# Feed-forward tail: new PSUM banks for the last gate/up block, later reload of the residual, and a reordered hand-over into the down projection

A Trainium2 kernel in raw Bass, reviewed for correctness before it was run.

## The reference

~~~python
import jax, jax.numpy as jnp
from jax import lax
import numpy as np
D_MODEL = 1024
BATCH = 1
SEQ = 512
DEPTH = 1
CHUNK = 64
Q_BLOCK = 128
N_BRANCH = 3
ATTN_HEADS = 8
ATTN_HEAD_DIM = 64
ATTN_WIDTH = ATTN_HEADS * ATTN_HEAD_DIM
POOL_WINDOWS = (2, 4, 8, 16)
POOL_GROUPS = 4
POOL_WIDTH = 512
POOL_GROUP_DIM = POOL_WIDTH // POOL_GROUPS
CONV_WIDTH = 512
CONV_K = 3
FFN_HIDDEN = -(-(8 * D_MODEL) // (3 * 256)) * 256
RMS_EPS = 1e-6
NEG_INF = -1e30
IN_SPLITS = (ATTN_WIDTH, ATTN_WIDTH, ATTN_WIDTH, ATTN_HEADS, POOL_WIDTH,
             CONV_WIDTH, CONV_WIDTH, CONV_WIDTH, N_BRANCH * D_MODEL)
IN_COLS = sum(IN_SPLITS)
IN_SPLIT_POINTS = tuple(int(p) for p in np.cumsum(IN_SPLITS)[:-1])
kernel_name = "hybrid_fox_pool_shortconv_gated_block"
def rms_norm(x, g):
    xf = x.astype(jnp.float32)
    y = xf * lax.rsqrt(jnp.mean(xf * xf, axis=-1, keepdims=True) + RMS_EPS)
    return (y * g.astype(jnp.float32)).astype(x.dtype)
def forgetting_attention(q, k, v, f_logit, b_f):
    B, S, H, Dh = q.shape
    log_f = jax.nn.log_sigmoid((f_logit + b_f).astype(jnp.float32))
    F = jnp.cumsum(log_f, axis=1)
    F_k = F.transpose(0, 2, 1)
    nblk = S // Q_BLOCK
    q_blocks = q.reshape(B, nblk, Q_BLOCK, H, Dh).swapaxes(0, 1)
    F_q_blocks = F.reshape(B, nblk, Q_BLOCK, H).swapaxes(0, 1)
    q_pos_blocks = jnp.arange(S, dtype=jnp.int32).reshape(nblk, Q_BLOCK)
    k_pos = jnp.arange(S, dtype=jnp.int32)
    scale = Dh ** -0.5
    def one_block(args):
        q_i, F_q_i, pos_i = args
        logits = jnp.einsum('bqhd,bkhd->bhqk', q_i, k).astype(jnp.float32) * scale
        decay = F_q_i.transpose(0, 2, 1)[..., :, None] - F_k[..., None, :]
        mask = k_pos[None, :] <= pos_i[:, None]
        logits = jnp.where(mask, logits + decay, NEG_INF)
        p = jax.nn.softmax(logits, axis=-1)
        return jnp.einsum('bhqk,bkhd->bqhd', p.astype(v.dtype), v)
    out = lax.map(one_block, (q_blocks, F_q_blocks, q_pos_blocks))
    return out.swapaxes(0, 1).reshape(B, S, H * Dh)
def multiscale_pool(u, pool_w, pool_scale):
    B, S, C = u.shape
    uf = u.astype(jnp.float32)
    c0 = jnp.pad(jnp.cumsum(uf, axis=1), ((0, 0), (1, 0), (0, 0)))
    n_avail = jnp.arange(1, S + 1, dtype=jnp.float32)[:, None]
    outs = []
    for g, w in enumerate(POOL_WINDOWS):
        sl = slice(g * POOL_GROUP_DIM, (g + 1) * POOL_GROUP_DIM)
        cg = c0[..., sl]
        lag = jnp.pad(cg, ((0, 0), (w, 0), (0, 0)))[:, :S + 1]
        mean = (cg - lag)[:, 1:] / jnp.minimum(n_avail, float(w))
        outs.append(mean - uf[..., sl])
    d = jnp.stack(outs, axis=2).astype(u.dtype)
    y = jnp.einsum('bsgc,gcd->bsgd', d, pool_w).reshape(B, S, C)
    return y * pool_scale
def short_gated_conv(v, gate_b, gate_c, conv_w):
    C = v.shape[-1]
    z = gate_c * v
    y = lax.conv_general_dilated(z, conv_w[:, None, :], window_strides=(1,),
                                 padding=[(CONV_K - 1, 0)],
                                 dimension_numbers=('NWC', 'WIO', 'NWC'),
                                 feature_group_count=C)
    return gate_b * y
def setup_inputs(seed: int = 0) -> dict:
    key = jax.random.key(seed)
    ks = jax.random.split(key, 18)
    f32 = jnp.float32
    def nrm(k, shape, fan_in):
        return jax.random.normal(k, shape, f32) * (fan_in ** -0.5)
    return {
        "x": jax.random.normal(ks[0], (BATCH, SEQ, D_MODEL), f32),
        "attn_norm": 1.0 + 0.05 * jax.random.normal(ks[1], (DEPTH, D_MODEL), f32),
        "w_in": nrm(ks[2], (DEPTH, D_MODEL, IN_COLS), D_MODEL),
        "b_forget": jax.random.uniform(ks[3], (DEPTH, ATTN_HEADS), f32, 1.0, 4.0),
        "b_gate": 0.1 * jax.random.normal(ks[4], (DEPTH, N_BRANCH * D_MODEL), f32),
        "w_proj_attn": nrm(ks[5], (DEPTH, ATTN_WIDTH, D_MODEL), ATTN_WIDTH),
        "pool_w": nrm(ks[6], (DEPTH, POOL_GROUPS, POOL_GROUP_DIM, POOL_GROUP_DIM), POOL_GROUP_DIM),
        "pool_scale": 1.0 + 0.1 * jax.random.normal(ks[7], (DEPTH, POOL_WIDTH), f32),
        "w_proj_pool": nrm(ks[8], (DEPTH, POOL_WIDTH, D_MODEL), POOL_WIDTH),
        "conv_w": nrm(ks[9], (DEPTH, CONV_K, CONV_WIDTH), CONV_K),
        "w_proj_conv": nrm(ks[10], (DEPTH, CONV_WIDTH, D_MODEL), CONV_WIDTH),
        "w_out": nrm(ks[11], (DEPTH, D_MODEL, D_MODEL), D_MODEL),
        "ffn_norm": 1.0 + 0.05 * jax.random.normal(ks[12], (DEPTH, D_MODEL), f32),
        "w_gate_up": nrm(ks[13], (DEPTH, D_MODEL, 2 * FFN_HIDDEN), D_MODEL),
        "w_down": nrm(ks[14], (DEPTH, FFN_HIDDEN, D_MODEL), FFN_HIDDEN),
        "final_norm": 1.0 + 0.05 * jax.random.normal(ks[15], (D_MODEL,), f32),
    }
def reference(x, attn_norm, w_in, b_forget, b_gate, w_proj_attn, pool_w, pool_scale,
              w_proj_pool, conv_w, w_proj_conv, w_out, ffn_norm, w_gate_up, w_down,
              final_norm):
    B, S, D = x.shape
    for l in range(DEPTH):
        h = rms_norm(x, attn_norm[l])
        proj = h @ w_in[l]
        q, k, v, f_logit, u, cv, cb, cc, g = jnp.split(proj, IN_SPLIT_POINTS, axis=-1)
        heads = (B, S, ATTN_HEADS, ATTN_HEAD_DIM)
        y_a = forgetting_attention(q.reshape(heads), k.reshape(heads), v.reshape(heads),
                                   f_logit, b_forget[l]) @ w_proj_attn[l]
        y_b = multiscale_pool(u, pool_w[l], pool_scale[l]) @ w_proj_pool[l]
        y_c = short_gated_conv(cv, cb, cc, conv_w[l]) @ w_proj_conv[l]
        gates = jax.nn.sigmoid(g + b_gate[l]).reshape(B, S, N_BRANCH, D)
        mixed = gates[..., 0, :] * y_a + gates[..., 1, :] * y_b + gates[..., 2, :] * y_c
        x = x + mixed @ w_out[l]
        h = rms_norm(x, ffn_norm[l])
        a, b = jnp.split(h @ w_gate_up[l], 2, axis=-1)
        x = x + (jax.nn.silu(a) * b) @ w_down[l]
    return rms_norm(x, final_norm)
_drawn_inputs = setup_inputs
def setup_inputs(seed=0):
    import zlib
    import numpy as np
    out = dict(_drawn_inputs(seed))
    spreads = {}
    factors = {}
    for name, (base, spread) in spreads.items():
        noise = np.random.default_rng([zlib.crc32(name.encode()), seed]).standard_normal(out[name].shape)
        drawn = base * np.exp(spread * noise) if base else spread * noise
        out[name] = __import__('jax').numpy.asarray(drawn.astype(out[name].dtype))
    for name, factor in factors.items():
        out[name] = (out[name] * factor).astype(out[name].dtype)
    return out
~~~

## The kernel before

This version passed the check below.

Parts that the change does not touch are left out, as marked.

~~~python
from contextlib import ExitStack
import concourse.bass as bass
from concourse import mybir
ALU = mybir.AluOpType
ACT = mybir.ActivationFunctionType
F32 = mybir.dt.float32
F32R = mybir.dt.float32r
I32 = mybir.dt.int32
AX_X = mybir.AxisListType.X
P = 128
SLOTS = 3
UB = 8
EPS = 1e-6
NEG_INF = -1e30
STAGES = [("norm", 1, 0), ("front", 1, 9), ("pair", 4, 5), ("mix", 1, 6), ("rounds", 1, 90),
          ("out", 1, 8),
          ("ffn_first", 1, 2), ("ffn_head", 1, 6), ("turns", 1, 119),
          ("ffn_last", 1, 2), ("down", 1, 77)]
ROUNDS = [(0, 2)] + [(i, br) for i in range(1, 4) for br in range(3)]
PER_ROUND = 9
PARTS, LOADS = PER_ROUND * len(ROUNDS), 3 * len(ROUNDS)
LATER = ("out", "ffn_first", "ffn_head", "turns")
TURNS = range(4, 21)
PER_TURN = 7
TURN_LOADS = 2 * len(TURNS)
LAST_STAGES = ("ffn_last", "down")
RAISED = {
    "free0": dict(front=1, pair=2, mix=1, out=2, ffn_first=1, ffn_head=1),
    "free1": dict(front=1, pair=2, mix=1, out=2, ffn_first=1, ffn_head=1),
    "free2": dict(front=1, pair=1, mix=1, out=2, ffn_head=1, ffn_last=1),
    "free3": dict(front=1, pair=5, mix=1, out=2, ffn_head=1, ffn_last=1),
    "free4": dict(front=2, pair=4, mix=2, out=2, ffn_head=1),
    "free5": dict(front=3, pair=4, mix=1, out=2, ffn_head=1),
    "free6": dict(front=2, pair=4, mix=1, out=2, ffn_first=1),
    "free7": dict(norm=1, front=2, pair=1, out=2),
    "full0": dict(norm=2, out=2, down=1), "full1": dict(norm=2, out=2),
    "full2": dict(norm=2, out=2, down=3),
    "full3": dict(norm=2, pair=5, out=1, down=1),
    "full4": dict(pair=4, out=2, down=2),
    "full5": dict(front=2, pair=4, out=2, down=1),
    "full6": dict(front=1, pair=4, out=2, ffn_first=1, down=2),
    "full7": dict(norm=1, front=1, pair=1, out=1),
    "op_hi": dict(norm=16, front=8, pair=14, rounds=8, out=8),
    "op_lo": dict(front=4, pair=3, rounds=8),
    "scalar_tile": dict(norm=4, front=3, out=8, ffn_first=1, ffn_head=1, down=4),
    "vector_tile": dict(norm=4, front=2, pair=1, ffn_first=1, down=4),
    "row_max": dict(pair=2), "exp_done": dict(pair=2), "probs": dict(pair=2),
    "v_lo_part": dict(pair=2),
    "vector_step": dict(norm=9, front=23, pair=13, mix=6, ffn_first=3, ffn_head=5, turns=10, ffn_last=1,
                        down=3),
}
def stage_of(name):
    first = 0
    for s, times, units in STAGES:
        if s == name:
            return first, units
# ... lines 57 to 76 left out
def hybrid_block(nc, x, attn_norm, w_in, b_forget, b_gate, w_proj_attn, pool_w, pool_scale,
# ... lines 78 to 80 left out
    S, D = x.shape
    H = b_forget.shape[1]
    AW = w_proj_attn.shape[1]
    HD = AW // H
    FH = w_down.shape[1]
    TB, DB, WB, FB = S // P, D // P, AW // P, FH // P
    POOL_WINDOWS = (2, 4, 8, 16)
    PAD = max(POOL_WINDOWS)
    SCALE = float(HD) ** -0.5
# ... lines 90 to 92 left out
    COL_Q, COL_K, COL_V, COL_F = 0, AW, 2 * AW, 3 * AW
    COL_U = COL_F + H
    COL_CV, COL_CB, COL_CC = COL_U + AW, COL_U + 2 * AW, COL_U + 3 * AW
    COL_G = COL_U + 4 * AW
    V_ATTN, V_FFN, V_GATE = 0, DB, 2 * DB
    V_SCALE = V_GATE + 3 * DB
    V_CONV = V_SCALE + WB
    N_VECS = V_CONV + conv_k * WB
    with ExitStack() as ctx:
        def sb(name, shape, dt=F32):
            return ctx.enter_context(nc.sbuf_tensor(name, shape, dt))
        def sem(name):
            return ctx.enter_context(nc.semaphore(name))
# ... lines 106 to 114 left out
        OPERANDS_AT = 16512
        COLS = (DB + FB) * 2 * S + S
# ... lines 117 to 123 left out
        TAIL = 2 * DB * S + 6 * WB * S + 2 * DB * S
# ... lines 125 to 130 left out
        WIDE_AT = 2 * DB * S + 3 * 9 * 2 * P
        wide = nc.alloc_sbuf_tensor_at("wide", [P, DB * S], F32, offset=OPERANDS_AT + 4 * WIDE_AT)
        x2_kept = nc.dram_tensor("x2_kept", [S, D], F32, kind="Internal").ap()
        diag_r = nc.alloc_sbuf_tensor_at("diag_r", [P, 2 * S], F32R, offset=OPERANDS_AT + 4 * (COLS + S))
        WORK_AT = OPERANDS_AT + 4 * (COLS + 2 * DB * S + 9 * UB * P)
# ... lines 136 to 153 left out
        H_HI, H_LO = opnd(0, DB)
        BR = [opnd(2 * DB * S + 2 * WB * S * b, WB) for b in range(3)]
# ... lines 156 to 158 left out
        PT_AT = [0, 4 * P, 7 * P, 9 * P]
        PT_COLS = 11 * P
        PT = [(T0 + 8 * S + 2 * PT_COLS * a, T0 + 8 * S + 2 * PT_COLS * a + PT_COLS)
              for a in range(2)]
        DF = [(PT[0][0] + S * j, PT[0][0] + S * (j + 1)) for j in (0, 2)]
        PW_HI, PW_LO = PT[0][0] + 4 * S, PT[0][0] + 5 * S
        MX_HI, MX_LO = opnd(T0, DB)
        HID = 2 * DB * S
        VECS_AT, WARM = S - P, 20
        VALUE_UNITS = 4
        POOL_IN = ((0, 1), (1, 1), (2, 1), (3, 1))
        F_UNIT, F_BANK, F_USE = 8, 4, 2
        PAIR, V_BANK = S // 2, 4
        POOL_MAP = ((5, 2, 1), (6, 2, 1), (7, 2, 1), (5, 3, 2))
# ... lines 173 to 229 left out
        CV, CB, CY, PV_LO, PV = 1, 2, 3, 4, 5
        HALF = D // 2
        ACC = 4
        PARTS_AT, ROUNDS_AT = stage_of("rounds")[0], stage_of("rounds")[0] % SLOTS
        B11, B21, PRJ_A, T2, T1, T3, B22, PRJ_B, T4 = range(PER_ROUND)
        SUM2, SUM3, SUM4, SUM1 = range(4)
        TRIO = ((0, 1, 2), (4, 5, 6))
        YIELDS = (3, 7)
# ... lines 238 to 249 left out
        PLACES = 8
        FOURTH = 2
        TURNS_AT, TURN_SLOT = stage_of("turns")[0], stage_of("turns")[0] % SLOTS
        F11, F21, F2, F1, F3, F22, F4 = range(PER_TURN)
        TRIO2 = ((4, 5, 6), (7, 0, 1))
        GATES_AT, UPS_AT = (3, 5), (4, 0)
        TILES = {v: TURNS[v - 1] // 2 for v in range(1, len(TURNS)) if TURNS[v - 1] % 2}
        SUMMED = list(TILES.values()) + [0, 1, 10]
        LAST_TURN, LAST_UNITS = len(TURNS) - 1, stage_of("ffn_last")[1]
        def turn_part(v, j):
            return TURNS_AT + PER_TURN * v + j
        def place(v, j):
# ... lines 262 to 280 left out
        JUNK_OUT, JUNK, FG = 5, 2, 4
# ... lines 282 to 285 left out
        F_LOW, F_COLS, F_ROWS = 32, 40, ((0, 0), (1, 0), (0, 2), (1, 2))
        vec_rows = work[0:N_VECS, PAD + 5 * S:PAD + 5 * S + P]
        pw_raw = big_y[:, 0:4 * P]
        L_AT = [0, 3 * P, 6 * P, 9 * P]
        L_COLS = 13 * P
        F_AT = 2 * L_COLS
        f_hi, f_lo = [big_y[r:r + H, F_AT:F_AT + S] for r in (0, F_LOW)]
        RSTD, DIAG = big_y[:, 0:S], big_y[:, S:2 * S]
        TW = 2 * P
        S4_, S2_, S3_, S1_, A11, A21, A12, A22 = 0, 1, 2, 3, 4, 5, 7, 8
        TILE = 9 * TW
        R = FB // 2
        RING = 3 * SLOTS
        NU = stage_of("down")[0]
        U_2, U_3, U_4 = NU + 2 * R, NU + 5 * R, NU + 6 * R
        AB, DB_, FB_, EB = (2, 3), (6, 7), (4, 5), (0, 1)
        SPARE, SPARE_AT = 2 * SLOTS, 2 * DB * S - D
        ROWS4 = [(r,) for r in range(4)] + [(r, r + 1) for r in range(4, R - 1, 2)] + [(R - 1,)]
        LATE, LAST = 5, R - 2
        ROWS3 = [(0,)] + [(r, r + 1) for r in range(1, R, 2)]
        QUARTER = HALF // 2
        PIECES = [[(0, HALF)], [(0, HALF)], [(0, HALF)], [(0, QUARTER), (QUARTER, HALF)]]
        LAST_BANKS = AB
        SS_OUT, SS_DOWN, SS_LAST = 48, 56, 20
        SS_SUM, MINUS_HALF = 26, 60
        def down_raw(k, half, n=1):
            if k == SPARE:
                return early_32[:, SPARE_AT + half * HALF:SPARE_AT + (half + n) * HALF]
            return raw[:, k % SLOTS, half * HALF:(half + n) * HALF]
# ... lines 315 to 320 left out
        banks = [ctx.enter_context(nc.psum_tensor(f"bank{b}", [P, S], F32)) for b in range(8)]
# ... lines 322 to 363 left out
        turn_summed, turn_kept = sem("turn_summed"), sem("turn_kept")
        turn_posted, turn_gates, turn_hid = sem("turn_posted"), sem("turn_gates"), sem("turn_hid")
        def landed_down(k):
            if k == SPARE:
                return spare_in, 32
            before = (NU - PARTS + LOADS - PER_TURN * len(TURNS) + TURN_LOADS) // SLOTS * 32
            for q in range(k % SLOTS, k + 1, SLOTS):
                before += {SPARE: 0, 2 * R: 16}.get(q, 32)
            return landed[k % SLOTS], before
        def wait_full(eng, b, stage, i, k):
# ... lines 374 to 380 left out
        def _(sp):
            def load(stage, i, j, halves, width=P):
                n, s = unit(stage, i, j)
                if stage == "out" and j < SLOTS:
# ... lines 385 to 387 left out
                    sp.sem_inc(loads_begun, 1)
                elif stage == "ffn_last":
                    s = last_slot(j)
                    turn_raw_read(j)
# ... lines 392 to 401 left out
            def turn_raw_read(m):
                v, part, sums = ((-2, F22, 3), (-1, F21, 4), (-1, F22, 3))[m]
                v += len(TURNS)
                sp.wait_ge(w_lo, turn_part(v, part) + 1)
                sp.wait_ge(turn_summed, 4 * v + sums)
            def columns(w, col):
# ... lines 408 to 493 left out
            for v, block in enumerate(TURNS):
                for n, halves in enumerate(gate_up_columns(block)):
                    if 2 * v + n < SLOTS:
                        sp.wait_ge(w_lo, TURNS_AT - SLOTS + 2 * v + n + 1)
                    elif n == 0:
                        sp.wait_ge(w_lo, turn_part(v - 2, F22) + 1)
                        sp.wait_ge(turn_summed, 4 * (v - 2) + 3)
                    else:
                        sp.wait_ge(w_lo, turn_part(v - 1, F21) + 1)
                        sp.wait_ge(turn_summed, 4 * (v - 1) + 4)
                    s, _ = turn_load(v, n)
                    sp.sem_inc(loads_begun, 1)
                    for src, at in halves:
                        sp.dma_start(raw[:, s, at * P:(at + 4) * P].rearrange(
                            "p (k c) -> p k c", c=P), src.rearrange("(k p) c -> p k c", p=P)
                                     ).then_inc(landed[s], 16)
            for n, c in enumerate(gate_up_columns(TURNS[-1] + 1)):
                load("ffn_last", 0, n, c)
            def load_down(k, blocks):
                signal = spare_in if k == SPARE else landed[k % SLOTS]
                for at, (row, c) in enumerate(blocks):
                    sp.dma_start(down_raw(k, at),
                                 w_down[row * P:(row + 1) * P, c * HALF:(c + 1) * HALF]
                                 ).then_inc(signal, 16)
            for r in range(R):
                if r == SPARE:
                    sp.wait_ge(used, NU)
                elif r == SPARE + SLOTS:
                    sp.wait_ge(w_lo, NU + 2 * (SPARE - SLOTS) + 2)
                elif r < SLOTS - LAST_UNITS:
                    turn_raw_read(LAST_UNITS + r)
                else:
                    sp.wait_ge(w_lo, NU - SLOTS + r + 1 if r < SLOTS else NU + 2 * (r - SLOTS) + 2)
                sp.sem_inc(loads_begun, 1)
                load_down(r, [(2 * r, 1), (2 * r, 0)])
                if r == SLOTS - 1:
                    sp.wait_ge(used, turn_part(LAST_TURN, F22) + 1)
                if SLOTS - 1 <= r < SLOTS - 1 + TB:
                    t = r - SLOTS + 1
                    sp.dma_start(big_x[:, t * D:(t + 1) * D], x2_kept[t * P:(t + 1) * P, :]
                                 ).then_inc(x2_back, 16)
            for r in range(R):
                sp.wait_ge(w_lo, U_2 + 3 * (r - SLOTS) + 3 if r >= SLOTS
                           else NU + 2 * (R + r - SLOTS) + 2)
                sp.sem_inc(loads_begun, 1)
                load_down(R + r, [(2 * r, 0), (2 * r + 1, 0)])
            for q, rows in enumerate(ROWS3):
                if q < SLOTS:
                    sp.wait_ge(w_lo, U_2 + 3 * (R + q - SLOTS) + 3)
                else:
                    sp.wait_ge(w_lo, U_3 + ROWS3[q - SLOTS][-1] + 1)
                    sp.wait_ge(summed, 3 * R + ROWS3[q - SLOTS][-1] + 1)
                sp.sem_inc(loads_begun, 1)
                load_down(2 * R + q, [(2 * r + 1, 1) for r in rows])
            sp.wait_ge(used, U_2 + 6)
            sp.dma_start(final_g, final_norm.rearrange("(a d) -> a d", a=1).to_broadcast([P, D])
                         ).then_inc(final_g_in, 16)
            n = 0
            for t in range(TB):
                for lo, hi in PIECES[t]:
                    n += 1
                    for c, scaled in ((0, out_left), (1, out_right)):
                        if t < TB - 1 or c == 1:
                            sp.wait_ge(scaled, n)
                            sp.dma_start(out[t * P:(t + 1) * P, c * HALF + lo:c * HALF + hi],
                                         sent(t, c)[:, lo:hi]).then_inc(stored, 16)
# ... lines 560 to 612 left out
        def _(pe):
# ... lines 614 to 812 left out
            TOK = S // 2
# ... lines 814 to 928 left out
                if j == 4:
                    turn_x1(0)
            def x1_part(j, c):
                s = unit("ffn_first", 0, j)[1]
                if c == 0:
                    unit_ready("ffn_first", 0, j)
                    begin(j, "ffn_first", 0, 1)
                def split(k):
                    wait_free(pe, k, "out", 0, 2)
                mm = product(j, s, [(k, k) for k in range(4 * c, 4 * c + 4)], H_HI, H_LO,
                             c == 0, c == 1, ready=split)
                if c == 1:
                    mm.then_inc(used, 1)
            x1_part(0, 0)
            turn_x1(1)
            x1_part(1, 0)
            x1_part(0, 1)
            x1_part(1, 1)
            pe.wait_ge(vector_tile, count("vector_tile", "ffn_first", 0, 1))
            begin(6, "ffn_first", 0, 1)
            pe.wait_ge(diag_lo, 1)
            nc.tensor.matmul(banks[6][:], ones_r[:], diag_r[:, 0:S], start=True, stop=False)
            nc.tensor.matmul(banks[6][:], ones_r[:], diag_r[:, S:2 * S], start=False, stop=True
                             ).then_inc(full[6], 1)
            def gate_up(stage, i, j):
                a = (2 * j + 2) % 6
                k = j // 3 + 1
                whole(a, stage, i, 2 * j, k, H_HI, H_LO)
                whole(a + 1, stage, i, 2 * j + 1, k, H_HI, H_LO)
            IN_PAIRS = (0, 4, 1, 5, 2, 6, 3, 7)
            def unit_in_pairs(b, j, k, before, signal):
                s = unit_ready("ffn_head", 0, j)
                begin(b, "ffn_head", 0, k)
                for n in range(4):
                    if before:
                        pe.wait_ge(again_lo, n + 1)
                    mm = product(b, s, [(c, c) for c in IN_PAIRS[2 * n:2 * n + 2]], H_HI, H_LO,
                                 n == 0, n == 3)
                    if signal and n < 3:
                        mm.then_inc(h_used, 1)
                mm.then_inc(used, 1)
            whole(2, "ffn_head", 0, 0, 1, H_HI, H_LO)
            unit_in_pairs(3, 1, 1, False, True)
            unit_in_pairs(4, 2, 1, True, False)
            whole(5, "ffn_head", 0, 3, 1, H_HI, H_LO)
            gate_up("ffn_head", 0, 2)
            def turn_product(v, j, b, x, first):
                pe.wait_ge(w_lo, turn_part(v, j) + 1)
                to = banks[b][:, 0:TOK]
                wh, wl = turn_at(whi, v, j), turn_at(wlo, v, j)
                for k in range(4):
# ... lines 980 to 993 left out
            for v in range(len(TURNS)):
                a, b, d = TRIO2[v % 2]
                if v == 0:
                    for x in (a, b):
                        wait_free(pe, x, "ffn_head", 0, 1)
                    wait_free(pe, d, "ffn_first", 0, 1)
                elif v == 1:
                    wait_free(pe, a, "out", 0, 2)
                    for x in (b, d):
                        wait_free(pe, x, "ffn_head", 0, 1)
                else:
                    pe.wait_ge(turn_gates, 2 * (v - 2) + 2)
                    pe.wait_ge(turn_posted, 4 * (v - 2) + 4)
                turn_product(v, F11, a, rows_of(0, 0), True)
                turn_product(v, F21, b, rows_of(4, 0), True)
                if v == 0:
                    pe.wait_ge(sums_lo_done, 8)
                pe.wait_ge(turn_kept, 3 * v + 1)
                turn_product(v, F2, a, turn_sums_of(SUM2), False)
                turn_product(v, F1, d, turn_sums_of(SUM1), True)
                pe.wait_ge(turn_kept, 3 * v + 2)
                turn_product(v, F3, a, turn_sums_of(SUM3), False)
                pe.wait_ge(turn_posted, 4 * v + 1)
                turn_product(v, F22, b, turn_sums_of(SUM4), True)
                pe.wait_ge(turn_kept, 3 * v + 3)
                turn_product(v, F4, a, rows_of(4, 1), False)
            gate_up("ffn_last", 0, 0)
            pe.wait_ge(turn_gates, 2 * len(TURNS))
            pe.wait_ge(turn_posted, 4 * len(TURNS))
            def times(b, high, low, u, m, first, last, onto=False, piece=(0, HALF)):
                h, l = high[:, m * P:(m + 1) * P], low[:, m * P:(m + 1) * P]
                wh, wl = [ring_part(w, u)[:, piece[0]:piece[1]] for w in (whi, wlo)]
                to = banks[b][:, piece[0]:piece[1]]
                nc.tensor.matmul(to, h, wh, start=first, stop=False, skip_group_check=onto)
                nc.tensor.matmul(to, h, wl, start=False, stop=False, skip_group_check=onto)
                return nc.tensor.matmul(to, l, wh, start=False, stop=last, skip_group_check=onto)
            def both(pair, high, low, u, r, adds=None, onto=False, raises=1):
                pe.wait_ge(w_lo, u + 1)
                for m in range(2):
                    if r == 0 and not onto:
                        begin(pair[m], "down", 0, 1)
                    if r == 0 and onto:
                        pe.wait_ge(added, adds + m)
                    mm = times(pair[m], high, low, u, m, r == 0 and not onto, r == R - 1, onto)
                    if r == R - 1 and m == 0:
                        mm.then_inc(full[pair[m]], 1)
                if raises:
                    mm.then_inc(used, raises)
            for r in range(R):
                pe.wait_ge(hid_lo, SUMMED.index(r) + 1)
                both(AB, hid(r, A11 + 2), hid(r, A11), NU + 2 * r, r)
                both(DB_, hid(r, S1_ + 2), hid(r, S1_), NU + 2 * r + 1, r)
# ... lines 1046 to 1074 left out
        def _(act):
            def split_hi(stage, i, j):
                n, s = unit(stage, i, j)
                from_slot = last_slot(j) if stage == "ffn_last" else s
                act.wait_ge(landed[from_slot], 32 * loads_before(stage, i, j))
                if stage == "out" and j < SLOTS:
                    act.wait_ge(used, weight_part(len(ROUNDS) - 1, (T1, B22, T4)[j]) + 1)
                elif stage == "ffn_last":
                    act.wait_ge(used, turn_part(LAST_TURN, (F1, F22, F4)[j]) + 1)
                elif not (stage == "front" and n < SLOTS):
                    act.wait_ge(used, n - SLOTS + 1)
# ... lines 1086 to 1250 left out
            TOK = S // 2
# ... lines 1252 to 1344 left out
            split_hi("out", 0, 6)
            split_hi("out", 0, 7)
            for m in range(4):
                x1_hi(m)
            split_hi("out", 0, 8)
            split_hi("out", 0, 9)
            for t in range(TB):
                squares("out", range(4, 8), JUNK_OUT, SS_OUT + 4, t, 4 + t)
            split_hi("out", 0, 10)
            for m in range(4, 8):
                x1_hi(m)
            def parts_hi(u, src, n=1):
                if u < NU + 2 * (SLOTS - LAST_UNITS):
                    act.wait_ge(used, NU - LAST_UNITS)
                elif u < NU + 2 * SLOTS:
                    act.wait_ge(used, NU - SLOTS + (u - NU) // 2 + 1)
                else:
                    act.wait_ge(used, max(NU, u + n - RING))
                nc.scalar.copy(ring_part(whi, u, n), src).then_inc(w_hi, n)
            def down_hi(r):
                act.wait_ge(*landed_down(r))
                parts_hi(NU + 2 * r, down_raw(r, 0))
                act.wait_ge(summed, r + 1)
                parts_hi(NU + 2 * r + 1, chain(r))
            def silu(stage, j):
                a = (2 * j + 2) % 6
                wait_unit(act, stage, 0, 2 * j)
                nc.scalar.activation(wk(SG), banks[a][:], ACT.Silu).then_inc(free[a], 1)
            def hidden_hi(r):
                act.wait_ge(hid_sums, SUMMED.index(r) + 1)
                nc.scalar.copy(hid(r, S1_ + 2, 2), hid_32(r, S1_, 2)).then_inc(hid_hi, 1)
            nc.scalar.preload_act_table(ACT.Silu)
            nc.scalar.copy(ones_r[:], ones[:, 0:P])
            act.wait_ge(root_parts, 1)
            for t in range(TB):
                ins = nc.scalar.activation(diag_r[:, S + t * P:S + (t + 1) * P], ident[:], ACT.Copy,
                                           scale=root_lo[:, t:t + 1])
            ins.then_inc(diag_lo, 1)
            split_hi("ffn_first", 0, 3)
            split_hi("ffn_first", 0, 4)
            wait_full(act, 6, "ffn_first", 0, 1)
            nc.scalar.copy(RSTD, banks[6][:]).then_inc(free[6], 1)
            def second_hi(r):
                act.wait_ge(used, NU + 2 * r + 2 if r >= 2 else NU - LAST_UNITS)
                act.wait_ge(hid_lo, SUMMED.index(r) + 1)
                nc.scalar.copy(high2(r, S4_, 3), hid_32(r, S4_, 3)).then_inc(hid2_hi, 1)
            wait_free(act, 0, "ffn_first", 0, 1)
            tile(wk(SG), wk(A1), ACT.Silu)
            split_hi("ffn_head", 0, 3)
            def high_again(kk):
                act.wait_ge(wide_scaled, kk + 1)
# ... lines 1396 to 1418 left out
            def turn_hi(v, j, src, n=1):
                for q in range(j, j + n):
# ... lines 1421 to 1423 left out
                    else:
                        act.wait_ge(used, turn_part(at // PLACES, min(at % PLACES, F4)) + 1)
                nc.scalar.copy(turn_at(whi, v, j, n), src).then_inc(w_hi, n)
            def turn_raw_hi(v, j, x):
# ... lines 1428 to 1433 left out
            def turn_keep(v, j, to):
                act.wait_ge(used, turn_part(v, j) + 1)
                nc.scalar.copy(to, banks[TRIO2[v % 2][0]][:, 0:TOK]).then_inc(turn_kept, 1)
            def left(at):
# ... lines 1438 to 1440 left out
            def turn_last_gate(v):
                act.wait_ge(used, turn_part(v, F4) + 1)
                nc.scalar.activation(right(GATES_AT[v % 2]), banks[TRIO2[v % 2][0]][:, 0:TOK],
                                     ACT.Silu).then_inc(turn_gates, 1)
            turn_raw_hi(0, F11, 0)
            wait_free(act, 5, "ffn_head", 0, 1)
            silu("ffn_head", 2)
            first_sums_hi(0)
            for v in range(len(TURNS)):
# ... lines 1450 to 1457 left out
                act.wait_ge(turn_summed, 4 * v + 4)
                turn_hi(v, F4, turn_sum(2))
                turn_keep(v, F2, left(u))
                act.wait_ge(turn_posted, 4 * v + 1)
                nc.scalar.activation(left(g), left(g), ACT.Silu).then_inc(turn_gates, 1)
                if v in TILES:
                    hidden_hi(TILES[v])
                if v + 1 < len(TURNS):
                    turn_raw_hi(v + 1, F11, 0)
                else:
                    split_hi("ffn_last", 0, 0)
                turn_keep(v, F3, right(u))
                if v + 1 < len(TURNS):
                    first_sums_hi(v + 1)
                else:
                    split_hi("ffn_last", 0, 1)
            turn_last_gate(len(TURNS) - 1)
            hidden_hi(0)
            hidden_hi(1)
            down_hi(0)
            wait_free(act, 1, "ffn_head", 0, 1)
            silu("ffn_last", 0)
            down_hi(1)
            second_hi(0)
            second_hi(1)
            hidden_hi(R - 1)
            down_hi(2)
            def third_hi(r):
                act.wait_ge(used, U_2 + 3 * r + 3)
                nc.scalar.copy(hid(r, A12 - 2, 2), hid_32(r, A12, 2)).then_inc(hid3_hi, 1)
            nc.scalar.preload_act_table_set("natural_log_exp_and_others")
            for r in range(3, R):
                down_hi(r)
                if r >= 5:
                    second_hi(r - 3)
            for r in range(R):
                u, s = U_2 + 3 * r, (R + r) % SLOTS
                act.wait_ge(summed, R + 2 * r + 1)
                parts_hi(u, raw[:, s, 0:2 * HALF], 2)
                act.wait_ge(summed, R + 2 * r + 2)
                parts_hi(u + 2, chain(r))
                if r < 3:
                    second_hi(R - 3 + r)
                if r >= 3:
                    third_hi(r - 3)
            def left_square(t, adds):
                act.wait_ge(added, adds)
                act.wait_ge(scalar_tile, count("scalar_tile", "down", 0, t))
                tile(wk(JUNK), tok(big_x, t, 0), ACT.Square,
                     accum_out=stat[:, SS_DOWN + t:SS_DOWN + t + 1])
            for q, rows in enumerate(ROWS3):
                s = (2 * R + q) % SLOTS
# ... lines 1510 to 1553 left out
        def _(dve):
# ... lines 1555 to 1567 left out
            def split_lo(stage, i, j):
                n, s = unit(stage, i, j)
                from_slot = last_slot(j) if stage == "ffn_last" else s
                dve.wait_ge(w_hi, n + 1)
                nc.vector.tensor_tensor(wlo[:, s, :], raw[:, from_slot, :],
# ... lines 1573 to 1797 left out
            TOK = S // 2
# ... lines 1799 to 2012 left out
            ins.then_inc(vector_tile, 1)
            def parts_lo(u, src, n=1):
                dve.wait_ge(w_hi, u + n)
                nc.vector.tensor_tensor(ring_part(wlo, u, n), src, ring_part(whi, u, n).bitcast(F32),
                                        ALU.subtract).then_inc(w_lo, n)
            def first_sum(r):
                dve.wait_ge(*landed_down(r))
                if r == 3:
                    dve.wait_ge(used, NU)
                nc.vector.tensor_tensor(chain(r), down_raw(r, 0), down_raw(r, 1),
                                        ALU.add).then_inc(summed, 1)
            def gate_rows(stage, j):
                a = 0 if stage == "ffn_first" else 2
                wait_unit(dve, stage, 0, j)
                nc.vector.tensor_tensor(wk(A1), banks[a][:], RSTD, ALU.mult).then_inc(free[a], 1)
            def up_rows(stage, j):
                a = 0 if stage == "ffn_first" else 2
                wait_unit(dve, stage, 0, j + 1)
                nc.vector.tensor_tensor(wk(B1), banks[a + 1][:], RSTD, ALU.mult
                                        ).then_inc(free[a + 1], 1)
            def gate_times_up(stage, k, slot):
                dve.wait_ge(scalar_tile, count("scalar_tile", stage, 0, k))
                wait_free(dve, 1 if stage == "ffn_first" else 3, stage, 0, 1)
                step(nc.vector.tensor_tensor(hid_32(0, slot, 2), wk(SG), wk(B1), ALU.mult))
            def scaled(stage, j, block, sums=True):
                a, k = (2 * j + 2) % 6, j // 3 + 1
                wait_free(dve, a, stage, 0, k)
                wait_unit(dve, stage, 0, 2 * j + 1)
                nc.vector.tensor_tensor(hid_32(block // 2, A12 if block % 2 else A11, 2), wk(SG),
                                        banks[a + 1][:], ALU.mult).then_inc(free[a + 1], 1)
                if block % 2 and sums:
                    wait_free(dve, a + 1, stage, 0, k)
                    hid_sum(block // 2)
            def hid_sum(r):
                whole_tile = hid_32(r, 0, 9)
                nc.vector.tensor_tensor(
                    pair_of(hid_32(r, S3_, 2)), two(whole_tile[:, A11 * TW:], A22 - A11),
                    hid_32(r, A21).unsqueeze(1).to_broadcast([P, 2, TW]), ALU.subtract
                    ).then_inc(hid_sums, 1)
                dve.wait_ge(hid_sums, SUMMED.index(r) + 1)
                step(nc.vector.scalar_tensor_tensor(
                    out=hid_32(r, S2_), in0=hid_32(r, S1_), scalar=-1.0, in1=hid_32(r, A11),
                    op0=ALU.mult, op1=ALU.subtract))
                nc.vector.scalar_tensor_tensor(
                    out=hid_32(r, S4_), in0=hid_32(r, A12), scalar=-1.0, in1=hid_32(r, S2_),
                    op0=ALU.mult, op1=ALU.subtract)
            def hid_low(r):
                dve.wait_ge(hid_hi, SUMMED.index(r) + 1)
                nc.vector.tensor_tensor(hid(r, S1_, 2), hid_32(r, S1_, 2), hid(r, S1_ + 2, 2).bitcast(F32),
                                        ALU.subtract).then_inc(hid_lo, 1)
            def down_lo(r):
# ... lines 2064 to 2118 left out
            split_lo("ffn_head", 0, 5)
            scaled("ffn_head", 1, 2)
            dve.wait_ge(x2_away, 16 * TB)
            wide_sums_lo(0)
            def turn_sums(v):
# ... lines 2124 to 2127 left out
                if v > 0:
                    dve.wait_ge(w_lo, turn_part(v - 1, F1) + 1)
                nc.vector.tensor_tensor(turn_sum(1), b11, b12, ALU.add).then_inc(turn_summed, 1)
                nc.vector.tensor_tensor(b12, b12, b22, ALU.add).then_inc(turn_summed, 1)
# ... lines 2132 to 2134 left out
            def turn_last_sum(v):
                dve.wait_ge(turn_summed, 4 * v + 3)
                if v > 0:
                    dve.wait_ge(w_lo, turn_part(v - 1, F4) + 1)
                nc.vector.tensor_tensor(turn_sum(2), turn_sum(0), turn_raw(v, 0, 1), ALU.add
                                        ).then_inc(turn_summed, 1)
            def turn_lo(v, j, src, n=1):
                dve.wait_ge(w_hi, turn_part(v, j) + n)
                nc.vector.tensor_tensor(turn_at(wlo, v, j, n), src,
                                        turn_at(whi, v, j, n).bitcast(F32), ALU.subtract
                                        ).then_inc(w_lo, n)
            def turn_post(v, n, after, bank, at, half):
                to = work[:, at * S + half * TOK:at * S + (half + 1) * TOK]
                dve.wait_ge(turn_kept, 3 * v + after)
                nc.vector.tensor_tensor(to, banks[TRIO2[v % 2][bank]][:, 0:TOK], to, ALU.add
                                        ).then_inc(turn_posted, 1)
            def turn_hidden(v):
                block = TURNS[v]
                dve.wait_ge(turn_gates, 2 * v + 2)
                dve.wait_ge(turn_posted, 4 * v + 4)
                nc.vector.scalar_tensor_tensor(
                    out=hid_32(block // 2, A12 if block % 2 else A11, 2), in0=wk(UPS_AT[v % 2]),
# ... lines 2157 to 2162 left out
            turn_lo(0, F2, turn_sum(0, 2), 2)
            scaled("ffn_head", 2, 3, False)
            enter("turns")
            for v, block in enumerate(TURNS):
# ... lines 2167 to 2170 left out
                turn_lo(v, F3, turn_raw(v, 1, 0, 2), 2)
                dve.wait_ge(used, turn_part(v, F21) + 1)
                turn_post(v, 1, 1, 1, g, 0)
                turn_lo(v, F4, turn_sum(2))
                if v in TILES:
                    dve.wait_ge(turn_hid, v)
                    hid_sum(TILES[v])
                if not last:
                    turn_sums(v + 1)
                    turn_lo(v + 1, F11, turn_raw(v + 1, 0, 0, 2), 2)
                    turn_last_sum(v + 1)
                dve.wait_ge(used, turn_part(v, F1) + 1)
                turn_post(v, 2, 2, 2, u, 0)
                if last:
                    split_lo("ffn_last", 0, 0)
                turn_post(v, 3, 3, 2, u, 1)
                if not last:
                    turn_lo(v + 1, F2, turn_sum(0, 2), 2)
                else:
                    split_lo("ffn_last", 0, 1)
                    hid_sum(0)
                    wait_free(dve, 1, "ffn_head", 0, 1)
                    hid_sum(1)
                dve.wait_ge(used, turn_part(v, F22) + 1)
                dve.wait_ge(turn_posted, 4 * v + 2)
                turn_post(v, 4, 3, 1, u, 0)
                if v in TILES:
                    hid_low(TILES[v])
            turn_hidden(len(TURNS) - 1)
            def second_lo(r):
                dve.wait_ge(hid2_hi, r + 1)
                nc.vector.tensor_tensor(hid(r, S4_, 3), hid_32(r, S4_, 3), high2(r, S4_, 3).bitcast(F32),
                                        ALU.subtract).then_inc(hid2_lo, 1)
            enter("ffn_last")
            hid_low(0)
            hid_low(1)
            first_sum(0)
            down_lo(0)
            first_sum(1)
            first_sum(2)
            down_lo(1)
            second_lo(0)
            scaled("ffn_last", 0, 21)
            second_lo(1)
            down_lo(2)
            hid_low(R - 1)
            def third_lo(r):
                dve.wait_ge(hid3_hi, r + 1)
                nc.vector.tensor_tensor(hid(r, A12, 2), hid_32(r, A12, 2), hid(r, A12 - 2, 2).bitcast(F32),
                                        ALU.subtract).then_inc(hid3_lo, 1)
            def second_sums(r):
                k = R + r
                s = k % SLOTS
                dve.wait_ge(*landed_down(k))
                b12, b22 = raw[:, s, 0:HALF], raw[:, s, HALF:2 * HALF]
                nc.vector.tensor_tensor(b12, b12, b22, ALU.add).then_inc(summed, 1)
                nc.vector.tensor_tensor(chain(r), chain(r), b22, ALU.add).then_inc(summed, 1)
            def third_sum(q):
                rows, s = ROWS3[q], (2 * R + q) % SLOTS
                both = chain(rows[0], len(rows))
                nc.vector.tensor_tensor(both, both, raw[:, s, 0:len(rows) * HALF], ALU.add
                                        ).then_inc(summed, len(rows))
            def third_low(q):
                rows, s = ROWS3[q], (2 * R + q) % SLOTS
                for at, n in in_one(U_3 + rows[0], len(rows)):
                    parts_lo(U_3 + rows[at], raw[:, s, at * HALF:(at + n) * HALF], n)
            def fourth_low(n):
                rows = ROWS4[n]
                for at, n in in_one(U_4 + rows[0], len(rows)):
                    parts_lo(U_4 + rows[at], chain(rows[at], n), n)
            def add_to(t, c, what, sign, after=None):
# ... lines 2242 to 2384 left out
_INS = ["x", "attn_norm", "w_in", "b_forget", "b_gate", "w_proj_attn", "pool_w", "pool_scale",
        "w_proj_pool", "conv_w", "w_proj_conv", "w_out", "ffn_norm", "w_gate_up", "w_down",
        "final_norm"]
def kernel(**inputs):
# ... lines 2389 to 2394 left out
    for name in _INS:
        a = _np.ascontiguousarray(inputs[name])
        arrays[f"in_{name}_dram"] = a
        args.append(nc.dram_tensor(f"in_{name}_dram", a.shape, _mybir.dt.from_np(a.dtype),
                                   kind="ExternalInput").ap())
    shape = inputs["x"].shape
    args.append(nc.dram_tensor("out_0_dram", shape, F32, kind="ExternalOutput").ap())
# ... lines 2402 to 2405 left out
~~~

## The change

The last gate/up block moves from banks 2 and 3 to banks 0 and 1, so the down projection can start in its first pair `AB = (2, 3)` without waiting for that block's SiLU and product to be read out. The `RAISED` table and the bank formulas follow the move, and PE waits for turn 15 to leave banks 0 and 1. The reload of `x2_kept` moves behind the spare load of `w_down`, keeping those transfers away from the first down weights. On ACT and DVE the weight split of down row 2 is placed ahead of the Strassen-style sums of the last hidden tile, so PE gets weights sooner.

~~~diff
--- before.py
+++ after.py
@@ -24,12 +24,12 @@
 PER_TURN = 7
 TURN_LOADS = 2 * len(TURNS)
 LAST_STAGES = ("ffn_last", "down")
 RAISED = {
-    "free0": dict(front=1, pair=2, mix=1, out=2, ffn_first=1, ffn_head=1),
-    "free1": dict(front=1, pair=2, mix=1, out=2, ffn_first=1, ffn_head=1),
-    "free2": dict(front=1, pair=1, mix=1, out=2, ffn_head=1, ffn_last=1),
-    "free3": dict(front=1, pair=5, mix=1, out=2, ffn_head=1, ffn_last=1),
+    "free0": dict(front=1, pair=2, mix=1, out=2, ffn_first=1, ffn_head=1, ffn_last=1),
+    "free1": dict(front=1, pair=2, mix=1, out=2, ffn_first=1, ffn_head=1, ffn_last=1),
+    "free2": dict(front=1, pair=1, mix=1, out=2, ffn_head=1),
+    "free3": dict(front=1, pair=5, mix=1, out=2, ffn_head=1),
     "free4": dict(front=2, pair=4, mix=2, out=2, ffn_head=1),
     "free5": dict(front=3, pair=4, mix=1, out=2, ffn_head=1),
     "free6": dict(front=2, pair=4, mix=1, out=2, ffn_first=1),
     "free7": dict(norm=1, front=2, pair=1, out=2),
@@ -525,12 +525,10 @@
                 else:
                     sp.wait_ge(w_lo, NU - SLOTS + r + 1 if r < SLOTS else NU + 2 * (r - SLOTS) + 2)
                 sp.sem_inc(loads_begun, 1)
                 load_down(r, [(2 * r, 1), (2 * r, 0)])
-                if r == SLOTS - 1:
-                    sp.wait_ge(used, turn_part(LAST_TURN, F22) + 1)
-                if SLOTS - 1 <= r < SLOTS - 1 + TB:
-                    t = r - SLOTS + 1
+                if SPARE <= r < SPARE + TB:
+                    t = r - SPARE
                     sp.dma_start(big_x[:, t * D:(t + 1) * D], x2_kept[t * P:(t + 1) * P, :]
                                  ).then_inc(x2_back, 16)
             for r in range(R):
                 sp.wait_ge(w_lo, U_2 + 3 * (r - SLOTS) + 3 if r >= SLOTS
@@ -950,9 +948,9 @@
             nc.tensor.matmul(banks[6][:], ones_r[:], diag_r[:, 0:S], start=True, stop=False)
             nc.tensor.matmul(banks[6][:], ones_r[:], diag_r[:, S:2 * S], start=False, stop=True
                              ).then_inc(full[6], 1)
             def gate_up(stage, i, j):
-                a = (2 * j + 2) % 6
+                a = (2 * j + 2) % 6 if stage == "ffn_head" else 0
                 k = j // 3 + 1
                 whole(a, stage, i, 2 * j, k, H_HI, H_LO)
                 whole(a + 1, stage, i, 2 * j + 1, k, H_HI, H_LO)
             IN_PAIRS = (0, 4, 1, 5, 2, 6, 3, 7)
@@ -1016,8 +1014,10 @@
                 pe.wait_ge(turn_posted, 4 * v + 1)
                 turn_product(v, F22, b, turn_sums_of(SUM4), True)
                 pe.wait_ge(turn_kept, 3 * v + 3)
                 turn_product(v, F4, a, rows_of(4, 1), False)
+            pe.wait_ge(turn_gates, 2 * LAST_TURN)
+            pe.wait_ge(turn_posted, 4 * LAST_TURN)
             gate_up("ffn_last", 0, 0)
             pe.wait_ge(turn_gates, 2 * len(TURNS))
             pe.wait_ge(turn_posted, 4 * len(TURNS))
             def times(b, high, low, u, m, first, last, onto=False, piece=(0, HALF)):
@@ -1366,9 +1366,9 @@
                 parts_hi(NU + 2 * r, down_raw(r, 0))
                 act.wait_ge(summed, r + 1)
                 parts_hi(NU + 2 * r + 1, chain(r))
             def silu(stage, j):
-                a = (2 * j + 2) % 6
+                a = (2 * j + 2) % 6 if stage == "ffn_head" else 0
                 wait_unit(act, stage, 0, 2 * j)
                 nc.scalar.activation(wk(SG), banks[a][:], ACT.Silu).then_inc(free[a], 1)
             def hidden_hi(r):
                 act.wait_ge(hid_sums, SUMMED.index(r) + 1)
@@ -1479,10 +1479,10 @@
             silu("ffn_last", 0)
             down_hi(1)
             second_hi(0)
             second_hi(1)
+            down_hi(2)
             hidden_hi(R - 1)
-            down_hi(2)
             def third_hi(r):
                 act.wait_ge(used, U_2 + 3 * r + 3)
                 nc.scalar.copy(hid(r, A12 - 2, 2), hid_32(r, A12, 2)).then_inc(hid3_hi, 1)
             nc.scalar.preload_act_table_set("natural_log_exp_and_others")
@@ -2034,9 +2034,9 @@
                 dve.wait_ge(scalar_tile, count("scalar_tile", stage, 0, k))
                 wait_free(dve, 1 if stage == "ffn_first" else 3, stage, 0, 1)
                 step(nc.vector.tensor_tensor(hid_32(0, slot, 2), wk(SG), wk(B1), ALU.mult))
             def scaled(stage, j, block, sums=True):
-                a, k = (2 * j + 2) % 6, j // 3 + 1
+                a, k = (2 * j + 2) % 6 if stage == "ffn_head" else 0, j // 3 + 1
                 wait_free(dve, a, stage, 0, k)
                 wait_unit(dve, stage, 0, 2 * j + 1)
                 nc.vector.tensor_tensor(hid_32(block // 2, A12 if block % 2 else A11, 2), wk(SG),
                                         banks[a + 1][:], ALU.mult).then_inc(free[a + 1], 1)
@@ -2209,11 +2209,12 @@
             first_sum(1)
             first_sum(2)
             down_lo(1)
             second_lo(0)
-            scaled("ffn_last", 0, 21)
             second_lo(1)
+            scaled("ffn_last", 0, 21, False)
             down_lo(2)
+            hid_sum(R - 1)
             hid_low(R - 1)
             def third_lo(r):
                 dve.wait_ge(hid3_hi, r + 1)
                 nc.vector.tensor_tensor(hid(r, A12, 2), hid_32(r, A12, 2), hid(r, A12 - 2, 2).bitcast(F32),
~~~

## The check

The check is the build for the chip, then a run in the instruction-level simulator with its race detector on. The run must end, and the outputs must be finite and agree with the reference within bounds. The ways it can end:

A. it passes
B. a data race: two accesses to the same memory (SBUF, PSUM or DRAM) that nothing orders, a PSUM bank conflict among them
C. a semaphore race: a wait that different increments can meet, or an increment or clear that is not ordered with a wait and can change what the wait sees
D. deadlock or hang: instructions wait on each other for ever, whether the build finds the cycle, the simulator stops, or the run times out
E. NaN or inf turns up in an output or on the way
F. wrong values: finite, but they differ from the reference by more than the check allows
G. a read of memory that was never written or still holds another tile's data, or an access out of bounds
H. the build refuses the kernel: no space, an operand or instruction that the hardware rules do not allow, or a check of the builder such as low-precision accumulation
I. the chip stops the program with an error

## The review, before the run

**Banks 0 and 1 (safe).** `TURNS` has 17 entries. Turn 15 uses (7, 0, 1) and turn 16 uses (4, 5, 6). The new waits are `turn_gates` ≥ 2·16 = 32 and `turn_posted` ≥ 4·16 = 64. These are the totals after turn 15, so all reads of banks 0 and 1 are finished. ACT and DVE reach those values without needing the `ffn_last` products. The later waits for 34 and 68 still protect banks 4 to 6 for the down phase.

**`free` counts (safe).** `silu` raises `free[0]` and `scaled` raises `free[1]` once each in `ffn_last`. `RAISED` moves exactly these from free2/free3 to free0/free1. Counts for earlier stages do not change, so `wait_free(act, 1, "ffn_head", 0, 1)` keeps its value. PE, ACT and DVE all choose `a = 0` for `ffn_last`.

**x2 reload (safe).** `SPARE` is 6, so the four transfers go out at r = 6 to 9, inside `range(R)` with R = 11. At r = 6, `sp.wait_ge(used, NU)` is stronger than the old wait on F22 of the last turn. At r = 8 SP needs `w_lo` ≥ NU+12, which down rows up to 5 supply. The visible code shows nothing that needs x2 so early.

**Deadlock (none found).** ACT now runs `down_hi(2)`, then `hidden_hi(R - 1)`. DVE runs `scaled`, `down_lo(2)`, `hid_sum(R - 1)`, `hid_low(R - 1)`. `down_lo(2)` needs `w_hi` from `down_hi(2)`, which needs `used` ≥ NU and `summed` ≥ 3; both come earlier. `hidden_hi(10)` needs `hid_sums` ≥ 11, which comes after `down_lo(2)`. `second_lo(1)` needs `second_hi(1)`, already issued. The single `step` of `hid_sum` still falls in `ffn_last`.

**Hidden tile 10 (least trusted).** `scaled("ffn_last", 0, 21, False)` writes `hid_32(10, A12, 2)`, that is slots 7 and 8 (A12, A22), on DVE. It signals `free[1]`. The first instruction of `hid_sum(10)` reads A11 and A22 through `two(whole_tile[:, A11 * TW:], A22 - A11)`, also on DVE.

The old call took the branch `if block % 2 and sums:`, which runs `wait_free(dve, a + 1, stage, 0, k)` before `hid_sum`. Passing `False` skips that wait, and the new `hid_sum(R - 1)` call has none in front of it.

Could another wait cover it? Only `down_lo(2)` stands between. Its body is partly out of sight, but `parts_lo` waits on `w_hi` up to NU+6. On ACT, `down_hi(2)` waits for the landed weights, `used` ≥ NU and `summed` ≥ 3. The third `summed` comes from `first_sum(2)`, which precedes `scaled` on DVE. `second_hi(1)` waits for `used` ≥ NU - LAST_UNITS and for `hid_low(1)`, earlier too. None of these shows that the `scaled` write has completed.

The wait on `hid_sums` inside `hid_sum` comes after the read of A22, so it protects only the later read of A12. A11 and A21 from `turn_hidden(16)` are covered through `hid_low(0)`, `second_hi(0)` and `second_lo(0)`.

Program order on DVE is not a visibility guarantee: the Trainium skill's VectorE page says its DRAIN does not make a same-engine read-after-write safe. That page also reports one intervening DVE op removing the stale read on silicon, so the values may be right. A detector working from semaphores has no edge here.

The rest of the kernel supplies such edges even with operations between. Examples are `dve.wait_ge(turn_posted, 4 * v + 2)` before post 4 and `dve.wait_ge(turn_summed, 4 * v + 3)` in `turn_last_sum`. The closest parallel is `wait_free(dve, 1, "ffn_head", 0, 1)` before `hid_sum(1)`, the other tile whose `scaled` call passes `False`.

**Numerics, shapes.** The arithmetic, dtypes and access patterns do not change.

Chances: A 16%, B 75%, C 2%, D 3%, E 0.5%, F 1.5%, G 1%, H 0.5%, I 0.5%.

Forecast: B.

## The result

The version failed with a data race.

~~~text
RaceCondition: Single-core race (core 0)
READ(last_tile_32_52) without proper synchronization with prior op WRITE(last_tile_32_52) which is DVE instruction #872, but this READ is only synchronized with DVE instructions through #867.
Prior Instruction I-9801 : DVE TensorTensor wait:S[used]>=262 out=[dt.float32@last_tile_32_52_set+1792:[[2304, 128], [1, 512]]] in=[dt.float32@work_set+512:[[3072, 128], [1, 512]], dt.float32@bank1_set:[[512, 128], [1, 512]]] op=AluOpType.mult  update:S[free1]++1
Current Instruction I-9806 : DVE TensorTensor out=[dt.float32@last_tile_32_52_set+512:[[2304, 128], [1, 512]]] in=[dt.float32@last_tile_32_52_set+1024:[[2304, 128], [1024, 2], [1, 256]], dt.float32@last_tile_32_52_set+1280:[[2304, 128], [0, 2], [1, 256]]] op=AluOpType.subtract  update:S[hid_sums]++1
~~~

## The repair

A later version passed the same check. Against the failing version:

~~~diff
--- before.py
+++ after.py
@@ -2207,18 +2207,19 @@
             first_sum(0)
             down_lo(0)
             first_sum(1)
             first_sum(2)
             down_lo(1)
             second_lo(0)
             second_lo(1)
             scaled("ffn_last", 0, 21, False)
             down_lo(2)
+            wait_free(dve, 1, "ffn_last", 0, 1)
             hid_sum(R - 1)
             hid_low(R - 1)
             def third_lo(r):
                 dve.wait_ge(hid3_hi, r + 1)
                 nc.vector.tensor_tensor(hid(r, A12, 2), hid_32(r, A12, 2), hid(r, A12 - 2, 2).bitcast(F32),
                                         ALU.subtract).then_inc(hid3_lo, 1)
             def second_sums(r):
                 k = R + r
                 s = k % SLOTS
~~~

## Why

**The fault.** `scaled("ffn_last", 0, 21, False)` writes two slots of hidden tile 10, and the first instruction of `hid_sum(R - 1)` later reads one of them. Both run on DVE. In the failing version nothing on that path waits for the write to complete before the read is issued.

**The message decoded.** `TW = 2 * P` is 256 and `TILE = 9 * TW` is 2304, the row length in the message.

- The prior write starts at +1792 = 7·256, slot `A12`, and runs 512 elements. It covers `A12` and `A22`, elements 1792 to 2303. It multiplies `wk(SG)` by bank 1 and raises `free1`. Its `S[used]>=262` equals `NU`, the sum of all units ahead of `down`.
- The current read is the first instruction of `hid_sum`: `two(whole_tile[:, A11 * TW:], A22 - A11)`. It starts at +1024 = 4·256 (`A11`) with a second block 1024 further on, at +2048 = 8·256 (`A22`). Elements 2048 to 2303 are the upper half of the earlier write. It writes 512 elements from +512, slots `S3_` and `S1_`, and raises `hid_sums`.

**How the order was lost.** Before the change, `scaled` was called with `sums` true. Its branch `if block % 2 and sums:` ran `wait_free(dve, a + 1, stage, 0, k)` and then `hid_sum(block // 2)`. Passing `False` skips both lines. The change put `hid_sum(R - 1)` back after `down_lo(2)`, but not the wait.

The `dve.wait_ge(hid_sums, SUMMED.index(r) + 1)` inside `hid_sum` comes after the first read, so it cannot help that read. The printed waits nearest to it come through `down_hi(2)`. They ask for landed weights, `used` at `NU`, and `summed` at 3. The last is raised by `first_sum(2)`, which precedes `scaled` in the DVE stream.

The message says the read is synchronized only through #867, five before the write at #872. If `down_lo(1)` is two instructions and waits are not counted, counting back over `second_lo(1)`, `second_lo(0)` and `down_lo(1)` puts #867 at `first_sum(2)`. That fits, but the body of `down_lo` is left out, so it is an inference.

**The repair.** The single added line, `wait_free(dve, 1, "ffn_last", 0, 1)`, restores the missing edge. The multiply ends in `.then_inc(free[a + 1], 1)` with `a = 0`, so `free1` is raised by the very write that must finish. The wait stands directly before `hid_sum(R - 1)`. This is a cure, not a silencing: DVE now holds the read until the write has signalled. It mirrors `wait_free(dve, 1, "ffn_head", 0, 1)` before `hid_sum(1)`, the other tile whose `scaled` call passes `False`.

The new wait agrees with the changed `RAISED` row, where `free1` now counts `ffn_last=1`. Placed after `down_lo(2)`, it still lets that split run between the multiply and the sums.

**What is cleared.** The rest of the change stayed in the version that passed: banks 0 and 1, the two new PE waits, the later x2 reload, and the swap of `down_hi(2)` with `hidden_hi(R - 1)`. None of these causes the race.

**Not settled.** The body of `wait_free` is left out, so its target value is read from its uses. Whether putting the wait inside `scaled` would also pass was not run. No run shows whether the failing version's values were right.

## On a chip

Probably little or no harm, though nothing guarantees it: the Trainium skill's page "VectorE: DVE Perf Modes" says the DRAIN does not make a same-engine read-after-write safe, yet reports that one intervening DVE op removed the stale read on trn2. Here `down_lo(2)` stands between the write and the read. This kernel was not run on a chip.

## The review in hindsight

The forecast was right, and for the right cause. The deciding step was "Passing `False` skips that wait, and the new `hid_sum(R - 1)` call has none in front of it." The review followed the flag into the body of `scaled` and saw that it switched off two things, the call to `hid_sum` and the wait before it, while the change restored only one.

It then tried to close the suspicion by asking what else could cover the write. It traced the waits behind `down_lo(2)` back to `summed` ≥ 3 from `first_sum(2)`, which precedes the write. The tool's "through #867" against #872 fits that trace.

It also noticed that the `hid_sums` wait inside `hid_sum` comes after the first read, and it pointed to `hid_sum(1)` as the pattern to follow. The repair adds just that form of wait. The places it called safe were still present in the version that passed.

## What to carry to other kernels

When a flag turns off a call inside a helper and the call is issued again elsewhere, check which waits the same branch turned off, and carry each one to the new place. Two instructions on DVE still need a completion edge when the second reads what the first wrote; instructions placed between them do not satisfy the race detector by their presence alone. Trace every candidate wait back to the increment that meets it, and see whether that increment comes before or after the write in question.
